# A change to a kernel

A Trainium2 kernel in raw Bass. Each change is traced through the code before it is run; then its result is given, and at the end why.

## The inputs

From the reference program:

~~~python
D_MODEL = 1024
BATCH = 1
SEQ = 512
DEPTH = 1
CTX_LEN = 256
GRID_W = 64
EPS = 1e-6
HEAD_DIM = 64
ROPE_THETA = 10000.0
ATT_HEADS = 8
ATT_KV_HEADS = 2
ATT_GROUP = ATT_HEADS // ATT_KV_HEADS
WINDOW = 128
ATT_BLOCK = 128
ATT_Q_W = ATT_HEADS * HEAD_DIM
ATT_KV_W = ATT_KV_HEADS * HEAD_DIM
SSM_HEADS = 8
SSM_HEAD_DIM = 64
SSM_INNER = SSM_HEADS * SSM_HEAD_DIM
SSM_GROUPS = 2
SSM_STATE = 64
SSM_CONV = 3
SSM_CHUNK = 128
SSM_BC_W = SSM_GROUPS * SSM_STATE
SSM_XBC_W = SSM_INNER + 2 * SSM_BC_W
DT_MIN = 0.001
DT_MAX = 0.1
FNET_GROUPS = 8
FNET_GROUP_DIM = 64
FNET_WIDTH = FNET_GROUPS * FNET_GROUP_DIM
SCONV_WIDTH = 512
SCONV_K = 3
N_BRANCHES = 4
BRANCH_W = 512
IN_SIZES = (ATT_Q_W, ATT_KV_W, ATT_KV_W, SSM_INNER, SSM_XBC_W, 2 * SSM_HEADS, FNET_WIDTH, 3 * SCONV_WIDTH)
IN_PROJ_W = sum(IN_SIZES)
N_EXPERTS = 32
N_EXPERT_GROUPS = 8
EXPERTS_PER_GROUP = N_EXPERTS // N_EXPERT_GROUPS
TOP_K = 2
D_EXPERT = 512
EXPERT_BLOCK = 128
~~~

The reference program's inputs, by name, type and shape:

~~~text
x: float32 [1, 512, 1024]
c: float32 [1, 1024]
ctx: float32 [1, 256, 1024]
c_ctx: float32 [1024]
norm1_w: float32 [1, 1024]
norm2_w: float32 [1, 1024]
w_ada: float32 [1, 1024, 6144]
b_ada: float32 [1, 6144]
w_in: float32 [1, 1024, 4112]
attn_sink: float32 [1, 8]
ssm_conv_w: float32 [1, 3, 768]
ssm_conv_b: float32 [1, 768]
ssm_dt_bias: float32 [1, 2, 8]
ssm_a_log: float32 [1, 2, 8]
ssm_d: float32 [1, 8]
ssm_norm_w: float32 [1, 512]
sconv_w: float32 [1, 3, 512]
w_gate: float32 [1, 1024, 4096]
b_gate: float32 [1, 4096]
w_branch: float32 [1, 4, 512, 1024]
w_o: float32 [1, 1024, 1024]
w_router: float32 [1024, 32]
router_bias: float32 [32]
moe_w1: float32 [1, 32, 1024, 512]
moe_w3: float32 [1, 32, 1024, 512]
moe_w2: float32 [1, 32, 512, 1024]
final_norm_w: float32 [1024]
~~~

## The kernel

This version passes the check below. Parts that the changes do not touch are left out, as marked.

~~~python
from contextlib import ExitStack
import numpy as np
import concourse.bass as bass
from concourse import mybir
F32 = mybir.dt.float32
FR = mybir.dt.float32r
I32 = mybir.dt.int32
U32 = mybir.dt.uint32
ALU = mybir.AluOpType
ACT = mybir.ActivationFunctionType
AX = mybir.AxisListType
P = 128
D, KD = 1024, 8
S, NCH = 512, 4
SC, NCC = 256, 2
EPS = 1e-6
NEG = -1.0e30
HD = 64
NE, NG, EPG = 32, 8, 4
BLK = 128
MAXU = 2 * S // BLK + NE - 1
SLOTS = 3
UNIT = 4096
TILE = 1024
RING, HI_RING = 5, 3
ROUNDS = MAXU // SLOTS
HALF = BLK // 2
NTAB = 2 * (MAXU + 3)
C_ID, C_LE, C_GE, C_LT, C_GT, C_ONE, C_PERM, C_BD, C_MASK = 0, 128, 256, 384, 512, 640, 768, 896, 1152
C_N = C_MASK + 7 * 128
Q_G1, Q_G2, Q_GF, Q_BADA, Q_BG, Q_CW, Q_CB, Q_SW, Q_SN, Q_C, Q_EPS, Q_EPS4, Q_ZERO, Q_IOTA, Q_DUMP, Q_DST = (
    0, 8, 16, 24, 72, 104, 122, 128, 140, 144, 160, 161, 162, 163, 164, 165)
Q_N = 173
R_DTB, R_ALOG, R_D, R_SINK, R_RB, R_IE, R_IG, R_IB, R_IH = 0, 16, 32, 40, 48, 80, 112, 120, 248
R_N = 376
MIX_ORDER = (3, 2, 0, 1)
# ... lines 37 to 40 left out
    def tile(*jobs):
        nonlocal t, macc
        t += [*jobs, ("macc", macc)]
        if macc > 4 and macc % 4 == 1:
            t += [("mod", macc // 4)]
        macc += 1
# ... lines 47 to 63 left out
    def attention():
        nonlocal att_step
        h, att_step = att_step, att_step + 1
        return ([("S", h)] * (h < 32) + [("T", h - 2)] * (2 <= h < 34) + [("O", h - 3)] * (3 <= h < 35))
# ... lines 68 to 75 left out
    def side():
        nonlocal point
        point += 1
        if point % 2 == 1 and att_step < 35:
            return attention()
        if ssm and (point % 2 == 0 or point % 4 == 3 or len(ssm) < 5):
            return [x for x in [ssm.pop(0)] if x]
        return []
# ... lines 84 to 93 left out
def tile_of(s):
    k = s[0]
    if k in ("xbc", "xbcc"):
        return "xbc", s[1]
    if k in ("k", "kc", "v", "vc"):
        return (k[0],)
    if k in ("fu", "q", "cg", "sx", "bg", "zk", "gate", "wo", "macc"):
        return s
    if k == "proj":
        return "branch", s[1], s[2] // 2
    return None
def is_split(x):
    return x[0] not in ("v", "macc", "branch")
def tile_order():
    steps, order, first, last = timeline(), [], {}, {}
    for i, s in enumerate(steps):
        x = tile_of(s)
        if x is not None:
            if x not in last:
                order.append(x)
                first[x] = i
            last[x] = s
    cut = [x for x in order if is_split(x)]
    need = dict(first)
# ... lines 118 to 120 left out
    for x in reversed(order):
        if x[0] != "macc":
            soonest = need[x] = min(need[x], soonest)
    return sorted(order, key=lambda x: need[x]), last
ROT3 = {"xbc", "xbcc", "k", "kc", "dt", "v", "vc", "fu", "q", "rot", "cg", "sx", "bg", "wo", "dtr"}
def bank_plan(steps):
# ... lines 127 to 171 left out
def head(h):
    blk, g, j = h // 8, (h // 4) % 2, h % 4
    if blk == 0:
        return blk, g, j, [0, 1, 4, 5], 3 * P
    keys = [4, 5] + [c for c in (blk - 1, blk, blk + 1) if c < NCH]
    return blk, g, j, keys, 0
def hd_index(h):
    return h // 4 % 2 * 4 + h % 4
def chunk_cols(c):
    return c * P if c < NCH else S + 2 + (c - NCH) * P
class Tally:
    def __init__(self, eng):
        self.eng, self.count, self.last = eng, {}, None
    def __call__(self, sem, value=None):
        n = self.count.get(sem.name, 0) + 1 if value is None else value
        self.count[sem.name] = n
        self.last = (sem, n)
        return sem, 1
    def settle(self):
        if self.last:
            self.eng.wait_ge(*self.last)
            self.last = None
def build(nc, xT, ctxT, adaw, stream, consts, cossin, dft, cols, rows, wdt, wrt, wa, wb, w2, h2d, ybuf, outT):
    ctx = ExitStack()
    BASE = 16512
    def at(name, off, shape, dt=F32):
        return nc.alloc_sbuf_tensor_at(name, shape, dt, offset=BASE + off)
# ... lines 199 to 217 left out
    V = at("V", 65536, [P, 2, NCH * 256])
    E = at("E", 65536, [P, 2, S])
# ... lines 220 to 224 left out
    PT = at("PT", 73728 + 7680, [P, 640])
# ... lines 226 to 247 left out
    H = at("H", 177344, [P, KD, S])
    CT = at("CT", 193728, [P, C_N])
    o = 193728 + C_N * 4
    def up(n):
        return (n + 31) // 32 * 32
    QC = at("QC", o, [P, Q_N]); o += up(Q_N * 4)
    RW = at("RW", o, [P, R_N]); o += up(R_N * 4)
    WDT = at("WDT", o, [P, KD, 16]); o += up(512)
# ... lines 256 to 277 left out
    WR = at("WR", m0, [P, KD, NE]); m0 += 1024
# ... lines 279 to 299 left out
    bpi = at("bpi", m0, [P, 2, 8], I32); m0 += 64
    tabd = at("tabd", m0, [P, NTAB], I32); m0 += up(NTAB * 4)
    tabt = at("tabt", m0, [P, NTAB], I32); m0 += up(NTAB * 4)
    idx = at("idx", m0, [P, 4], U32); m0 += 32
    xr = [at(f"xr{h}", m0 + 2048 * h, [P, S]) for h in range(2)]; m0 += 4096
    lgT = at("lgT", m0, [NE, S])
    onep = at("onep", m0 + 2048, [P, 8, BLK]); oneb = at("oneb", m0 + 6144, [P, 8, NTAB])
    xs_ = [at(f"xs_{h}", m0 + 2048 * h, [P, S]) for h in range(2)]; m0 += 4096
    ysb = [at(f"ysb{h}", m0 + 2048 * h, [P, S]) for h in range(2)]; m0 += 4096
    sg = [at(f"sg{h}", m0 + 1024 * h, [P, S // 2]) for h in range(2)]; m0 += 2048
    at_ = [at(f"at_{h}", m0 + 1024 * h, [P, S // 2]) for h in range(2)]; m0 += 2048
    assert m0 <= 177344, m0
    gat = at("gat", 0, [P, 2, NCH, D])
    fin = at("fin", 32768, [P, NCH, D])
    sq3 = at("sq3", 49152, [P, KD, S])
    x2 = at("x2", 98304, [P, KD, S])
    rs2 = at("rs2", 114688, [P, S])
    psum = ctx.enter_context(nc.psum_tensor("psum", [P, 8, 512], F32))
    def bk(b, n=1):
        return psum[:, b:b + n, :].rearrange("p b n -> p (b n)")
    steps = timeline()
    plan = bank_plan(steps)
    full = [ctx.enter_context(nc.semaphore(f"bank_full{i}")) for i in range(8)]
    empty = [ctx.enter_context(nc.semaphore(f"bank_read{i}")) for i in range(8)]
    def sem(name):
        return ctx.enter_context(nc.semaphore(name))
    x_in, c_in, const_in, cs_in, dft_in, small_in = map(sem, "x_in c_in const_in cs_in dft_in small_in".split())
    tile_in = [sem(f"tile_in{i}") for i in range(RING)]
    ada_tile = [sem(f"ada_tile{i}") for i in range(2)]
    ada_in = [sem(f"ada_in{i}") for i in range(4)]
    hi_ready, lo_ready, hhi_ready, hlo_ready, zk_done, mhi_ready, mlo_ready = map(
        sem, "hi_ready lo_ready hhi_ready hlo_ready zk_done mhi_ready mlo_ready".split())
    wdt_in, macc_ready, sum_ready = sem("wdt_in"), sem("macc_ready"), sem("sum_ready")
    x_again, wr_in = sem("x_again"), sem("wr_in")
    dve_c, act_c, pool_c = sem("dve_chain"), sem("act_chain"), sem("pool_chain")
    sq_ready, silu_e, sil_ready = map(sem, "sq_ready silu_e sil_ready".split())
    hm_ready, h_ready, padz = map(sem, "hm_ready h_ready padz".split())
    conv_done, tanh_done, xbc_ready, rope_ready = map(sem, "conv_done tanh_done xbc_ready rope_ready".split())
    dt_abs, dt_exp, dta_ready, ea_ready, wdd_ready, cds_ready = map(sem, "dt_abs dt_exp dta_ready ea_ready wdd_ready cds_ready".split())
    z_tanh, sc_ready = sem("z_tanh"), sem("sc_ready")
    smax_ready, exp_done, prob_ready = sem("smax_ready"), sem("exp_done"), sem("prob_ready")
    xdd_ready, am_ready, xd_ready = map(sem, "xdd_ready am_ready xd_ready".split())
    m_ready, gm_ready, y_done, ysq_done, ystd, ynorm_done = map(sem, "m_ready gm_ready y_done ysq_done ystd ynorm_done".split())
    gate_done, merge_done = sem("gate_done"), sem("merge_done")
    xt_full, xs_ready, h_full, sig_ready, a1_done, act_ready = [
        [sem(f"{name}{h}") for h in range(2)] for name in "xt_full xs_ready h_full sig_ready a1_done act_ready".split()]
    at_full, at_ready, y_full, y_read, y_out, y_left, xr_in = [
        [sem(f"{name}{h}") for h in range(2)] for name in "at_full at_ready y_full y_read y_out y_left xr_in".split()]
    w13_free, xr_zero, idx_used, gathers_out, rows_home = map(sem, "w13_free xr_zero idx_used gathers_out rows_home".split())
    idx_ready = [sem(f"idx_ready{q}") for q in range(4)]
    w_in = [[sem(f"w_in{j}_{k}") for k in range(3)] for j in range(SLOTS)]
    gat_in, h2_out, tab_ready = [sem(f"gat_in{c}") for c in range(NCH)], sem("h2_out"), sem("tab_ready")
    fin_ready, fT_full, x2_ready, sq3_ready, ssq3_full, std3, out_ready, out_done, lg_ready, slot_ready = map(
        sem, "fin_ready fT_full x2_ready sq3_ready ssq3_full std3 out_ready out_done lg_ready slot_ready".split())
    sq2_ready, ha_ready, sum2_ready, half_ready = map(sem, "sq2_ready ha_ready sum2_ready half_ready".split())
    dg_ready, swk_ready, rst_ready = map(sem, "dg_ready swk_ready rst_ready".split())
    rexp, asg_ready, bex_ready, route_done, h2t_done = map(sem, "rexp asg_ready bex_ready route_done h2t_done".split())
    order, last_use = tile_order()
    raw_index = {}
    for x in order:
        same = sum((y[0] == "macc") == (x[0] == "macc") for y in raw_index)
        raw_index[x] = same
    split_tiles = [x for x in order if is_split(x)]
    split_index = {x: i for i, x in enumerate(split_tiles)}
    split_at = {}
    for s_ in timeline():
        x_ = tile_of(s_)
        if x_ in split_index and x_ not in [tile_of(q_) for q_ in split_at]:
            if split_index[x_] + 2 < len(split_tiles):
                split_at[s_] = split_index[x_] + 2
    def place(x):
        return ada_ring[:, raw_index[x] % 2, :] if x[0] == "macc" else ring[:, raw_index[x] % RING, :]
    def hi_place(x):
        return ring_hi[:, split_index[x] % HI_RING, :]
    def lo_place(x):
        return ring_lo[:, raw_index[x] % RING, :]
    def arrived(eng, x):
        n = 2 if x[0] == "macc" else RING
        i = raw_index[x]
        eng.wait_ge((ada_tile if x[0] == "macc" else tile_in)[i % n], 16 * (i // n + 1))
    def released(eng, x):
        s = last_use[x]
        if s[0] == "macc":
            eng.wait_ge(macc_ready, s[1] + 1)
        elif s[0] == "zk" and s[1] < 3:
            eng.wait_ge(zk_done, s[1] + 1)
        else:
            job_full(eng, ("z", 3) if s[0] == "zk" else s)
    def job_full(eng, s):
        b, n = plan[s]
        eng.wait_ge(full[b], n)
    def job_read(eng, s):
        b, n = plan[s]
        eng.wait_ge(empty[b], n)
    def claim(eng, s):
        b, n = plan[s]
        if n > 1:
            eng.wait_ge(empty[b], n - 1)
        return b
# ... lines 399 to 404 left out
    def _(sp):
        sp.dma_start(QC[:, :], cols).then_inc(small_in, 16)
        sp.dma_start(RW[:, :], rows).then_inc(small_in, 16)
        sp.dma_start(ada[0][:, :], adaw[0]).then_inc(ada_in[0], 16)
# ... lines 409 to 414 left out
        sp.dma_start(WDT[:, :, :], wdt).then_inc(wdt_in, 16)
        rings = {True: [], False: []}
        for i, x in enumerate(order):
            ada_side = x[0] == "macc"
            before, n = rings[ada_side], 2 if ada_side else RING
            if len(before) >= n:
                released(sp, before[-n])
            elif ada_side:
                sp.wait_ge(hlo_ready, KD)
                job_full(sp, ("dtr", 0))
            before.append(x)
            j = raw_index[x] % n
            sp.dma_start(place(x), stream[i]).then_inc((ada_tile if ada_side else tile_in)[j], 16)
            if x == ("wo", 2):
                job_full(sp, ("gate", MIX_ORDER[-1], 7))
                job_full(sp, ("proj", MIX_ORDER[-1], 7))
                sp.dma_start(WR[:, :, :], wrt).then_inc(wr_in, 16)
                sp.dma_start(H[:, :, :], xT).then_inc(x_again, 16)
            if x == ("xbc", 0):
                sp.dma_start(cs[:, :, :], cossin).then_inc(cs_in, 16)
            if x == ("fu", 2):
                job_full(sp, ("kc",))
                sp.dma_start(dftm[:, :, :, :], dft).then_inc(dft_in, 16)
        for c in range(NCH):
            sp.wait_ge(h2t_done, c + 1)
            sp.dma_start(h2d[c * P:(c + 1) * P, :], h2t[:, c, :]).then_inc(h2_out, 16)
        job_full(sp, ("bexp",))
        sp.wait_ge(h2_out, 16 * NCH)
        sp.wait_ge(route_done, 2)
        nh = sp.value_load(nbk[0:1, 0:1], min_val=0, max_val=MAXU)
        n = sp.value_load(nbk[0:1, 1:2], min_val=1, max_val=MAXU)
        with sp.Fori(0, ROUNDS) as i:
            for j in range(SLOTS):
                u = i * SLOTS + j
                with sp.If(u < n):
                    e = sp.value_load(brow[0:1, bass.ds(u, 1)], min_val=0, max_val=NE - 1)
                    for k, w in enumerate((wa, wb, w2)):
                        if k < 2:
                            sp.wait_ge(w13_free, u + 1)
                        else:
                            sp.wait_ge(y_full[0], u + 1)
                        if k == 1:
                            sp.wait_ge(gathers_out, 1)
                        sp.dma_start(ering[:, j, k, :], w[bass.ds(e, 1), :, :].rearrange("a p n -> (a p) n")
                                     ).then_inc(w_in[j][k], 16)
        for h, last in enumerate((n, nh)):
            sp.wait_ge(y_left[h], last + 1)
            sp.sem_inc(rows_home, 1)
        for c in range(NCH):
            sp.dma_start(gat[:, :, c, :], ybuf.rearrange("(k c p) n -> p k c n", k=2, p=P)[:, :, c, :]
                         ).then_inc(gat_in[c], 16)
        for k in range(KD):
            sp.wait_ge(out_ready, k + 1)
            sp.dma_start(outT[:, k, :], x2[:, k, :]).then_inc(out_done, 16)
        sp.wait_ge(out_done, 16 * KD)
    @block.tensor
    def _(pe):
        def mm(out, lhsT, rhs, start, stop):
            return nc.tensor.matmul(out, lhsT, rhs, start=start, stop=stop)
        ID = CT[:, C_ID:C_ID + P]
        def three(out, w_hi, w_lo, h_hi, h_lo, start, stop):
            mm(out, w_hi, h_hi, start, False)
            mm(out, w_hi, h_lo, False, False)
            return mm(out, w_lo, h_hi, False, stop)
        def to_columns(u):
            job_read(pe, ("mr", u))
            if u == 0:
                pe.wait_ge(const_in, 16)
            for j in range(4):
                o = (4 * u + j) * 2
                ins = mm(bk(0)[:, o:o + 2], modrow[:, u, j * P:j * P + P], CT[0:2, C_ID:C_ID + 2], True, True)
            return ins
        def split_there(x):
            pe.wait_ge(hi_ready, split_index[x] + 1)
            pe.wait_ge(lo_ready, split_index[x] + 1)
        def project(s, cols, x, ctx_side):
            b = claim(pe, s)
            hi, lo = hi_place(x), lo_place(x)
            h_hi, h_lo = (hchi, hclo) if ctx_side else (Hhi, Hlo)
            for k in range(KD):
                ins = three(bk(b)[:, 0:cols], hi[:, k * P:k * P + P], lo[:, k * P:k * P + P], h_hi[:, k, :], h_lo[:, k, :],
                            k == 0, k == KD - 1)
            return ins.then_inc(full[b], 1)
        for s in steps:
            k0 = s[0]
            if k0 in ("ssq", "ssqc"):
                if k0 == "ssq":
                    pe.wait_ge(const_in, 16)
                b = claim(pe, s)
                pe.wait_ge(sum_ready, 1 if k0 == "ssq" else 2)
# ... lines 505 to 584 left out
            elif k0 == "dec":
                b = claim(pe, s)
                pe.wait_ge(dta_ready, 1)
                for c in range(6):
                    o = c * 48
                    for col, (m, r0, r1) in zip((0, 8, 16, 24, 32), ((C_LE, 0, 8), (C_GE, 8, 16), (C_GT, 0, 8),
                                                                     (C_LT, 8, 16), (C_ONE, 0, 16))):
                        ins = mm(bk(b)[:, o + col:o + col + r1 - r0], CT[:, m:m + P], dta[:, c, r0:r1], True, True)
                ins.then_inc(full[b], 1)
            elif k0 == "xtr":
# ... lines 595 to 675 left out
            elif k0 == "S":
                blk, g, j, keys, _ = head(s[1])
                b = claim(pe, s)
                if s[1] == 0:
                    pe.wait_ge(rope_ready, 5)
                    job_read(pe, ("kc",))
                rows_ = slice(g * 64, g * 64 + 64)
                for i, c in enumerate(keys):
                    rhs = kT[rows_, c * P:c * P + P] if c < NCH else kcT[rows_, (c - NCH) * P:(c - NCH) * P + P]
                    ins = mm(bk(b, 2)[:, i * P:i * P + P], qT[rows_, j, blk * P:blk * P + P], rhs, True, True)
                ins.then_inc(full[b], 1)
            elif k0 == "T":
# ... lines 688 to 704 left out
            elif k0 == "gate":
                split_there(s)
                project(s, S, s, False)
            elif k0 == "proj":
                n, d = s[1:]
# ... lines 710 to 784 left out
            elif k0 == "tab":
                b = claim(pe, s)
                pe.wait_ge(tab_ready, 1)
                for i in range(8):
                    ins = mm(bk(b)[:, 0:NTAB], onep[:, i, :], oneb[:, i, :], i == 0, i == 7)
                ins.then_inc(full[b], 1)
        XT, HB, AT, YB = [bk(0), bk(1)], [bk(2), bk(3)], [bk(4), bk(5)], [bk(6), bk(7)]
        def tokens_in(h, count):
            pe.wait_ge(xr_in[h], 16 * count)
            for q in range(4):
                ins = nc.tensor.transpose(XT[h][:, q * P:q * P + P], xr[h][:, q * P:q * P + P], ID)
            ins.then_inc(xt_full[h], 1)
        def up_and_gate(h, j, count, arrived_at):
            pe.wait_ge(xs_ready[h], count)
            for k in range(KD):
                if k % 4 == 0:
                    pe.wait_ge(w_in[j][k // 4], arrived_at)
                o = k % 4 * P + k // 4 * HALF
                for c in range(2):
                    w = (k % 4 * 2 + c) * S
                    ins = mm(HB[h][c * HALF:c * HALF + HALF, :], xs_[h][:, o:o + HALF], ering[:, j, k // 4, w:w + S],
                             k == 0, k == KD - 1)
            ins.then_inc(h_full[h], 1)
        def act_turn(h, count):
            pe.wait_ge(act_ready[h], count)
            for q in range(2):
                ins = nc.tensor.transpose(AT[h][:, q * P:q * P + P], sg[h][:, q * P:q * P + P], ID)
            ins.then_inc(at_full[h], 1)
        def down(h, j, count, arrived_at):
            pe.wait_ge(at_ready[h], count)
            pe.wait_ge(y_read[h], count)
            pe.wait_ge(w_in[j][2], arrived_at)
            for f in range(4):
                o = f % 2 * P + f // 2 * HALF
                for c in range(2):
# ... lines 820 to 822 left out
                    if h == 0 and f + c == 0:
                        ins.then_inc(w13_free, 1)
            ins.then_inc(y_full[h], 1)
        pe.sem_inc(w13_free, SLOTS)
        pe.sem_inc(y_full[0], SLOTS)
        for c in range(NCH):
            job_read(pe, ("h2tr", c))
# ... lines 830 to 866 left out
    def _(act):
        t = Tally(act)
        def A(out, in_, f, **kw):
            return nc.scalar.activation(out, in_, f, **kw)
        act.wait_ge(small_in, 32)
        A(sil[:, :], QC[:, Q_C:Q_C + 16], ACT.Exp, scale=-1.0).then_inc(*t(silu_e))
        A(ea[:, :], RW[:, R_ALOG:R_ALOG + 16], ACT.Exp).then_inc(*t(ea_ready))
        act.wait_ge(x_in, 16)
# ... lines 875 to 879 left out
        def split_hi(i):
            x = split_tiles[i]
            arrived(act, x)
            if i >= HI_RING:
                released(act, split_tiles[i - HI_RING])
            A(hi_place(x), place(x), ACT.Copy).then_inc(*t(hi_ready))
            t.settle()
        for s in steps:
# ... lines 888 to 891 left out
            if k0 in ("ssq", "ssqc"):
                b, _n = plan[s]
                job_full(act, s)
                n, out = (S, rsx) if k0 == "ssq" else (SC, rsc)
                A(out[:, :], bk(b)[:, 0:n], ACT.Sqrt, scale=1.0 / D, bias=QC[:, Q_EPS:Q_EPS + 1]).then_inc(*t(empty[b], plan[s][1]))
            elif k0 == "mr":
                b, _n = plan[s]
# ... lines 899 to 990 left out
            elif k0 == "S":
                h = s[1]
                W = len(head(h)[3]) * P
# ... lines 994 to 998 left out
            elif k0 == "T":
                h = s[1]
                b, _n = plan[s]
                W = len(head(h)[3]) * P
# ... lines 1003 to 1017 left out
            elif k0 == "ynorm":
# ... lines 1019 to 1022 left out
                act.wait_ge(ysq_done, NCH)
                A(yst[:, 4:8], yst[:, 0:4], ACT.Sqrt, scale=1.0 / S, bias=QC[:, Q_EPS4:Q_EPS4 + 1]).then_inc(*t(ystd))
            elif k0 == "gate":
                n, d = s[1:]
# ... lines 1027 to 1031 left out
                else:
                    job_read(act, ("z", 3))
                    act.wait_ge(half_ready, 1)
                A(gth[:, :], bk(b), ACT.Tanh, scale=0.5, bias=half[:, n * 8 + d:n * 8 + d + 1]).then_inc(*t(empty[b], plan[s][1]))
            elif k0 == "proj" and s[1] == MIX_ORDER[-1]:
                k = s[2]
                act.wait_ge(merge_done, 3 * KD + k + 1)
                A(mhi[:, k, :], merged[:, k, :], ACT.Copy).then_inc(*t(mhi_ready))
            elif k0 == "wo":
                d = s[1]
                job_read(act, s)
                A(sqs[:, d, :], H[:, d, :], ACT.Square).then_inc(*t(sq2_ready))
                A(hA[:, d, :], H[:, d, :], ACT.Copy, scale=A1[:, d, 1:2]).then_inc(*t(ha_ready))
            elif k0 == "srow":
                b, _n = plan[s]
                job_full(act, s)
                A(srow[:, :], bk(b, 2), ACT.Copy).then_inc(*t(empty[b], plan[s][1]))
            elif k0 == "ssq2":
                b, _n = plan[s]
                job_full(act, s)
                A(rst[:, 0, :], bk(b)[:, 0:8].rearrange("p (c t) -> p c t", t=2)[:, :, 0], ACT.Sqrt, scale=1.0 / D,
                  bias=QC[:, Q_EPS:Q_EPS + 1]).then_inc(*t(empty[b], plan[s][1]))
            elif k0 == "h2tr":
                b, _n = plan[s]
                job_full(act, s)
                act.wait_ge(rst_ready, 1)
                A(h2t[:, s[1], :], bk(b, 2), ACT.Copy, scale=rst[:, 1, s[1]:s[1] + 1]).then_inc(*t(empty[b], plan[s][1]))
            elif k0 == "rt":
                b, _n = plan[s]
                job_full(act, s)
                A(lgT[:, :], bk(b)[0:NE, :], ACT.Copy).then_inc(*t(empty[b], plan[s][1]))
            elif k0 == "rtt":
                act.wait_ge(lg_ready, 1)
                A(w32[:, :, :], lg[:, :, :], ACT.Exp, scale=-1.0).then_inc(*t(rexp))
        HB, AT, YB = [bk(2), bk(3)], [bk(4), bk(5)], [bk(6), bk(7)]
        def sigma(h, count):
            act.wait_ge(h_full[h], count)
            A(sg[h][:, :], HB[h][:, 0:S // 2], ACT.Sigmoid).then_inc(sig_ready[h], 1)
        def act_columns(h, count):
            act.wait_ge(at_full[h], count)
            A(at_[h][:, :], AT[h][:, 0:S // 2], ACT.Copy).then_inc(at_ready[h], 1)
        def rows_out(h, count, full_at):
            act.wait_ge(y_full[h], full_at)
            act.wait_ge(y_left[h], count)
            A(ysb[h][:, :], YB[h], ACT.Copy).then_inc(y_read[h], 1)
        for h in range(2):
            act.sem_inc(y_read[h], 1)
        sigma(0, 1)
        act.wait_ge(route_done, 2)
        nh = act.value_load(nbk[0:1, 0:1], min_val=0, max_val=MAXU)
        n = act.value_load(nbk[0:1, 1:2], min_val=1, max_val=MAXU)
        with act.Fori(0, ROUNDS) as i:
            for j in range(SLOTS):
                u = i * SLOTS + j
                with act.If(u < n):
                    act_columns(0, u + 1)
                    with act.If(u < nh):
                        sigma(1, u + 1)
                        act_columns(1, u + 1)
                    with act.If(u + 1 < n):
                        sigma(0, u + 2)
                    with act.If(u < nh):
                        rows_out(1, u + 1, u + 1)
                    rows_out(0, u + 1, u + 1 + SLOTS)
        for k in range(KD):
            act.wait_ge(x2_ready, k + 1)
            A(sq3[:, k, :], x2[:, k, :], ACT.Square).then_inc(sq3_ready, 1)
        act.wait_ge(ssq3_full, 1)
        A(rs2[:, :], bk(2), ACT.Sqrt, scale=1.0 / D, bias=QC[:, Q_EPS:Q_EPS + 1]).then_inc(std3, 1)
    @block.vector
    def _(v):
        t = Tally(v)
        V_ = nc.vector
        def link(ins):
            ins.then_inc(*t(dve_c))
            t.settle()
        def TT(out, a, b, op):
            return V_.tensor_tensor(out, a, b, op)
        v.wait_ge(small_in, 32)
        V_.tensor_scalar(half[:, :], QC[:, Q_BG:Q_BG + 56], 0.5, None, ALU.mult).then_inc(*t(half_ready))
        v.wait_ge(silu_e, 1)
        link(V_.tensor_scalar(sil[:, :], sil[:, :], 1.0, None, ALU.add))
        link(V_.reciprocal(sil[:, :], sil[:, :]))
        TT(sil[:, :], sil[:, :], QC[:, Q_C:Q_C + 16], ALU.mult).then_inc(*t(sil_ready))
        def merge_lo(k):
            v.wait_ge(mhi_ready, k + 1)
            TT(mlo[:, k, :], merged[:, k, :], mhi[:, k, :].bitcast(F32), ALU.subtract).then_inc(*t(mlo_ready))
        def split_lo(i):
            x = split_tiles[i]
            v.wait_ge(hi_ready, i + 1)
            TT(lo_place(x), place(x), hi_place(x).bitcast(F32), ALU.subtract).then_inc(*t(lo_ready))
            t.settle()
        def conv(x, w, a, n):
            link(V_.scalar_tensor_tensor(a, x[:, 1:1 + n], w[1], a, ALU.mult, ALU.add))
            return V_.scalar_tensor_tensor(a, x[:, 2:2 + n], w[2], a, ALU.mult, ALU.add)
        def xbc_finish(m):
            v.wait_ge(tanh_done, m + 1)
            V_.scalar_tensor_tensor(xbcT[:, m, :], th[:, m % 2, 0:770], 1.0, acc[:, m % 2, 0:770], ALU.add,
                                    ALU.mult).then_inc(*t(xbc_ready))
        def norm_probs(h):
            W = len(head(h)[3]) * P
            v.wait_ge(exp_done, 2 * h + 2)
            link(TT(amx[:, h, 4:5], amx[:, h, 2:3], amx[:, h, 3:4], ALU.add))
            link(V_.reciprocal(amx[:, h, 5:6], amx[:, h, 4:5]))
            V_.tensor_scalar(sc[:, h % 3, 0:W], sc[:, h % 3, 0:W], amx[:, h, 5:6], None, ALU.mult).then_inc(*t(prob_ready))
        def hb(ap, n):
            return ap.unsqueeze(2).to_broadcast([P, ap.shape[1], n])
        for first, last in ((0, KD), (KD, KD + NCH)):
            v.wait_ge(sq_ready, first + 1)
            for k in range(first + 1, last):
                v.wait_ge(sq_ready, k + 1)
                ins = TT(sq[:, first, :], sq[:, first, :], sq[:, k, :], ALU.add)
                if k < last - 1:
                    link(ins)
            ins.then_inc(*t(sum_ready))
            t.settle()
        for s in steps:
# ... lines 1149 to 1168 left out
            elif s == ("mod", 0):
                job_full(v, s)
                TT(mods[:, 0:16, :], bk(b)[:, 0:32].rearrange("p (j w) -> p j w", w=2),
                   hb(QC[:, Q_BADA:Q_BADA + 16], 2), ALU.add).then_inc(*t(empty[b], plan[s][1]))
                job_read(v, s)
                link(V_.scalar_tensor_tensor(A1[:, :, :], mods[:, 8:16, :], 1.0, hb(QC[:, Q_G1:Q_G1 + 8], 2),
                                             ALU.add, ALU.mult))
                for k in range(KD):
# ... lines 1177 to 1207 left out
            elif k0 == "mod":
                job_full(v, s)
                o = 16 + 4 * (s[1] - 1)
                TT(mods[:, o:o + 4, :], bk(b)[:, 0:8].rearrange("p (j w) -> p j w", w=2),
                   hb(QC[:, Q_BADA + o:Q_BADA + o + 4], 2), ALU.add).then_inc(*t(empty[b], plan[s][1]))
            elif k0 == "xbcc":
                m = s[1]
# ... lines 1215 to 1224 left out
            elif k0 == "dt":
                job_full(v, s)
                T_ = [dts[:, i, :] for i in range(8)]
# ... lines 1228 to 1248 left out
            elif k0 == "dec":
                job_read(v, s)
                TT(wdd[:, :, :], dtv[:, :, :], dec[:, :, 16:32], ALU.mult).then_inc(*t(wdd_ready))
                for g in range(2):
                    r = slice(g * 64, g * 64 + 64)
                    for d in range(2):
                        V_.tensor_copy(cds[r, :, d, :], dec[r, :, 32 + d * 8 + g * 4:36 + d * 8 + g * 4]).then_inc(*t(cds_ready))
# ... lines 1256 to 1263 left out
            elif k0 == "sx":
# ... lines 1265 to 1269 left out
                if m < 2:
                    link(V_.memset(pads[:, m % 2, 1 + S:2 + S], 0.0))
                w = [QC[:, Q_SW + q * 4 + m:Q_SW + q * 4 + m + 1] for q in range(3)]
                x, a = pads[:, m % 2, :], acc[:, m % 2, 0:S]
                link(V_.tensor_scalar(a, x[:, 0:S], w[0], None, ALU.mult))
# ... lines 1275 to 1286 left out
            elif k0 == "S":
                h = s[1]
                keys, mo = head(h)[3:]
                W = len(keys) * P
# ... lines 1291 to 1304 left out
            elif k0 == "O":
                h = s[1]
                blk, g, j = head(h)[:3]
                r = slice(g * 64, g * 64 + 64)
                job_full(v, s)
                V_.tensor_copy(attT[r, j, blk * P:blk * P + P], bk(b)[r, 0:P]).then_inc(*t(empty[b], plan[s][1]))
# ... lines 1311 to 1364 left out
            elif k0 == "ytr":
                c = s[1]
                job_full(v, s)
                TT(ssmT[:, :, c * P:c * P + P], bk(b).rearrange("p (m n) -> p m n", m=4),
                   hb(QC[:, Q_SN:Q_SN + 4], P), ALU.mult).then_inc(*t(empty[b], plan[s][1]))
            elif k0 == "proj":
                n, d = s[1:]
# ... lines 1372 to 1383 left out
            elif k0 == "wo":
                d = s[1]
                if d == 0:
                    link(V_.tensor_scalar(A1[:, :, 0], mods[:, 16:24, 0], 0.5, None, ALU.mult))
                    merge_lo(KD - 1)
                    link(V_.scalar_tensor_tensor(A1[:, :, 1], mods[:, 32:40, 0], 1.0, QC[:, Q_G2:Q_G2 + 8], ALU.add,
                                                 ALU.mult))
                    v.wait_ge(x_again, 16)
# ... lines 1392 to 1420 left out
                def first_max(out, x, iota, tmp, sm):
                    n = x.shape[2]
                    link(V_.tensor_reduce(sm, x, AX.X, ALU.max))
                    link(TT(tmp, x, sm.unsqueeze(2).to_broadcast([P, NCH, n]), ALU.is_equal))
                    link(V_.scalar_tensor_tensor(tmp, tmp, -1000.0, iota.unsqueeze(1).to_broadcast([P, NCH, n]),
                                                 ALU.mult, ALU.add))
                    link(V_.tensor_reduce(sm, tmp, AX.X, ALU.min))
                    link(TT(out, tmp, sm.unsqueeze(2).to_broadcast([P, NCH, n]), ALU.is_equal))
# ... lines 1429 to 1432 left out
                def flat(x):
                    return x.rearrange("p c g -> p (c g)").unsqueeze(2).to_broadcast([P, NCH * 8, 4])
# ... lines 1435 to 1447 left out
            elif k0 == "cnt":
                job_full(v, s)
                C = cnt
# ... lines 1451 to 1458 left out
                link(V_.tensor_tensor_scan(ucat[:, 1, :], ucat[:, 0, :], ucat[:, 3, :], 0.0, ALU.add, ALU.add))
                link(V_.tensor_scalar(bex[:, :], ucat[:, 1, :], QC[:, Q_IOTA:Q_IOTA + 1], None, ALU.is_le))
                V_.tensor_reduce(bec[:, 0:1], bex[:, :], AX.X, ALU.add).then_inc(*t(bex_ready))
                link(TT(ucat[:, 2, :], ucat[:, 1, :], ucat[:, 0, :], ALU.subtract))
# ... lines 1463 to 1465 left out
                def each(x):
                    return x.unsqueeze(1).to_broadcast([P, NCH, NE])
# ... lines 1468 to 1481 left out
                link(TT(onep[:, :, :], RW[:, R_IH:R_IH + BLK].unsqueeze(1).to_broadcast([P, 8, BLK]), hb(bpf[:, 0], BLK),
                        ALU.is_equal))
                link(TT(oneb[:, :, :], RW[:, R_IB:R_IB + NTAB].unsqueeze(1).to_broadcast([P, 8, NTAB]),
                        hb(bpf[:, 1], NTAB), ALU.is_equal))
                TT(oneb[:, :, :], oneb[:, :, :], hb(QC[:, Q_DST:Q_DST + 8], NTAB), ALU.mult).then_inc(*t(tab_ready))
            elif k0 == "bexp":
                job_full(v, s)
# ... lines 1489 to 1491 left out
            elif k0 == "tab":
                job_full(v, s)
                link(V_.tensor_scalar(tabd[:, :], bk(b)[:, 0:NTAB], QC[:, Q_DUMP:Q_DUMP + 1], None, ALU.add))
                V_.tensor_scalar(tabt[:, :], tabd[:, :], 4 * S + 2 * S - 1, None, ALU.bitwise_and).then_inc(*t(slot_ready))
        XT, HB = [bk(0), bk(1)], [bk(2), bk(3)]
        def token_columns(h, count):
            v.wait_ge(xt_full[h], count)
            V_.tensor_copy(xs_[h][:, :], XT[h]).then_inc(xs_ready[h], 1)
        def silu_times(h, count):
            v.wait_ge(sig_ready[h], count)
            TT(sg[h][:, :], sg[h][:, :], HB[h][:, 0:S // 2], ALU.mult).then_inc(a1_done[h], 1)
            v.wait_ge(a1_done[h], count)
            TT(sg[h][:, :], sg[h][:, :], HB[h][:, S // 2:S], ALU.mult).then_inc(act_ready[h], 1)
        token_columns(0, 1)
# ... lines 1506 to 1531 left out
        for k in range(KD):
            if k == 0:
                v.wait_ge(sq3_ready, KD)
            V_.scalar_tensor_tensor(x2[:, k, :], x2[:, k, :], QC[:, Q_GF + k:Q_GF + k + 1], rs2[:, :], ALU.mult,
                                    ALU.mult).then_inc(out_ready, 1)
    @block.gpsimd
    def _(g_):
        t = Tally(g_)
        G_ = nc.gpsimd
        def hb(ap, n):
            return ap.unsqueeze(2).to_broadcast([P, ap.shape[1], n])
        seg_i = 0
        for s in steps:
            k0 = s[0]
            t.settle()
            if k0 == "st":
                d, k = s[1:]
                c = st_chunk[d][k]
                if s == ("st", 0, 0):
                    g_.wait_ge(wdd_ready, 1)
                    job_read(g_, ("z", 3))
                else:
                    job_full(g_, st_prev[s])
                job_read(g_, ("xtr", c))
                G_.tensor_tensor(xdd[:, :].rearrange("p (h n) -> p h n", h=8),
                                 xs[:, c, :].rearrange("p (h n) -> p h n", h=8),
                                 hb(wdd[:, c, d * 8:d * 8 + 8], HD), ALU.mult).then_inc(*t(xdd_ready))
            elif k0 == "seg":
                c, g, d = s[1:]
                if (c, g) == (0, 0):
                    job_full(g_, ("F", 3))
                    g_.wait_ge(rope_ready, 5)
                else:
                    job_full(g_, ("seg", (2 * c + g - 1) // 2, (2 * c + g - 1) % 2, d))
                m = C_LE if d == 0 else C_GE
                G_.tensor_tensor(Am[:, d, :].rearrange("p (h n) -> p h n", h=4),
                                 CT[:, m:m + P].unsqueeze(1).to_broadcast([P, 4, P]),
                                 hb(dta[:, c, d * 8 + g * 4:d * 8 + g * 4 + 4], P), ALU.mult).then_inc(*t(am_ready))
                if g == 0:
                    if c:
                        job_full(g_, ("y", c - 1, 1))
                    G_.tensor_tensor(xd[:, d, :].rearrange("p (h n) -> p h n", h=8),
                                     xs[:, c, :].rearrange("p (h n) -> p h n", h=8),
                                     hb(dtv[:, c, d * 8:d * 8 + 8], HD), ALU.mult).then_inc(*t(xd_ready))
        for c in range(NCH):
            job_read(g_, ("h2tr", c))
            job_read(g_, ("srow",))
            G_.tensor_tensor(h2t[:, c, :], h2t[:, c, :], srow[:, :], ALU.add).then_inc(*t(h2t_done))
        t.settle()
        g_.wait_ge(merge_done, 32)
        for h in range(2):
            g_.sem_inc(y_left[h], 1)
            G_.memset(xr[h][:, :], 0.0).then_inc(*t(xr_zero))
        t.settle()
        token_half = h2d.rearrange("s (a n) -> (s a) n", a=2)
        row_half = ybuf.rearrange("s (a n) -> (s a) n", a=2)
        def gather(h, col, count):
            G_.tensor_copy(idx[:, h:h + 1], tabt[:, col]).then_inc(idx_ready[h], 1)
            g_.wait_ge(idx_ready[h], count)
            g_.sem_inc(idx_used, 1)
            G_.indirect_dma_start(out=xr[h][:, :], out_offset=None, in_=token_half,
                                  in_offset=bass.IndirectOffsetOnAxis(ap=idx[:, h:h + 1], axis=0),
                                  bounds_check=2 * S - 1, oob_is_err=False).then_inc(xr_in[h], 16)
        def scatter(h, col, count):
            G_.tensor_copy(idx[:, 2 + h:3 + h], tabd[:, col]).then_inc(idx_ready[2 + h], 1)
            g_.wait_ge(idx_ready[2 + h], count)
            g_.wait_ge(y_read[h], count + 1)
            g_.sem_inc(idx_used, 1)
            G_.indirect_dma_start(out=row_half, in_=ysb[h][:, :], in_offset=None,
                                  out_offset=bass.IndirectOffsetOnAxis(ap=idx[:, 2 + h:3 + h], axis=0),
                                  bounds_check=4 * S - 1, oob_is_err=False).then_inc(y_out[h], 16)
            g_.wait_ge(y_out[h], 16 * count)
            g_.sem_inc(y_left[h], 1)
        g_.wait_ge(slot_ready, 1)
        g_.wait_ge(h2_out, 16 * NCH)
        for h in range(2):
            gather(h, slice(h, h + 1), 1)
        g_.sem_inc(gathers_out, 1)
        for h in range(2):
            g_.wait_ge(xt_full[h], 1)
            gather(h, slice(2 + h, 3 + h), 2)
        g_.wait_ge(xt_full[0], 2)
        gather(0, slice(4, 5), 3)
        g_.wait_ge(route_done, 2)
        nh = g_.value_load(nbk[0:1, 0:1], min_val=0, max_val=MAXU)
        n = g_.value_load(nbk[0:1, 1:2], min_val=1, max_val=MAXU)
        with g_.Fori(0, ROUNDS) as i:
            for j in range(SLOTS):
                u = i * SLOTS + j
                with g_.If(u < n):
                    with g_.If(u < nh):
                        g_.wait_ge(xt_full[1], u + 2)
                        gather(1, bass.ds(u * 2 + 5, 1), u + 3)
                    with g_.If(u + 1 < n):
                        g_.wait_ge(xt_full[0], u + 3)
                        gather(0, bass.ds(u * 2 + 6, 1), u + 4)
                    with g_.If(u < nh):
                        scatter(1, bass.ds(u * 2 + 1, 1), u + 1)
                    scatter(0, bass.ds(u * 2, 1), u + 1)
    ctx.close()
def constants():
    p, f = np.arange(P)[:, None], np.arange(P)[None, :]
    perm = np.zeros((P, P))
    for m in range(P):
        if m % HD < HD // 2:
            perm[m + HD // 2, m] = -1.0
        else:
            perm[m - HD // 2, m] = 1.0
    same = p // HD == f // HD
    w = 2 * np.pi * ((p % HD) * (f % HD) % HD) / HD
    prev = np.where(f >= p, 0.0, NEG)
    nxt = np.where(f <= p, 0.0, NEG)
    z = np.zeros((P, P))
    pack = [np.eye(P), p <= f, p >= f, p < f, p > f, np.ones((P, P)), perm, same * np.cos(w), same * np.sin(w),
            z, z, prev, z, nxt, z, z]
    consts = np.concatenate([np.asarray(x, np.float32) for x in pack], axis=1)
    t = np.arange(S)
    ang = 2 * np.pi * (t[:, None] * t[None, :] % S) / S
    nrm = 1.0 / np.sqrt(S * HD)
    dft = np.stack([np.cos(ang) * nrm, -np.sin(ang) * nrm]).astype(np.float32)
    dft = np.ascontiguousarray(dft.reshape(2, NCH, P, S).transpose(2, 0, 1, 3))
    pairs = HD // 4
    inv = np.float32(10000.0) ** (-np.arange(pairs, dtype=np.float32) / np.float32(pairs))
    row, col = (t // 64).astype(np.float32), (t % 64).astype(np.float32)
    a = np.concatenate([row[:, None] * inv, col[:, None] * inv], axis=1).astype(np.float32).T
    a = a[np.arange(P) % 32]
    cossin = np.ascontiguousarray(np.stack([np.cos(a), np.sin(a)], axis=1).astype(np.float32))
    return consts, cossin, dft
def kernel(**inputs):
    import numpy as _np
    import concourse.bacc as _bacc
    from concourse import mybir as _mybir
    from concourse.bass_utils import run_bass_kernel_spmd as _run
    a = {k: _np.asarray(v) for k, v in inputs.items()}
    def chan(x, n):
        return x.reshape(n, P, -1).transpose(1, 0, 2)
    xT = chan(a["x"][0].T, KD)
    ctxT = chan(a["ctx"][0].T, KD)
    w_in = a["w_in"][0]
    cut = _np.cumsum([0, 512, 128, 128, 512, 768, 16, 512, 1536])
    q, k, v, z, xbc, dt, fu, su = [w_in[:, cut[i]:cut[i + 1]] for i in range(8)]
    q = q.reshape(D, 2, 4, HD).transpose(0, 2, 1, 3).reshape(D, 512)
    in_tiles = {"xbc": xbc, "k": k, "v": v, "fu": fu, "q": q, "z": z}
    wo, wg = a["w_o"][0], a["w_gate"][0]
    def units(w):
        n = w.shape[1] // S
        return w.reshape(KD, P, n, S).transpose(2, 1, 0, 3).reshape(n, P, UNIT)
# ... lines 1679 to 1699 left out
    stream = _np.stack([tile(x) for x in tile_order()[0]])
    def col(x):
        return x.reshape(-1, P).T
    consts, cossin, dft = constants()
    cv = _np.stack([a["c"][0], a["c_ctx"]], axis=1)
    cols = _np.concatenate([
        col(a["norm1_w"][0]), col(a["norm2_w"][0]), col(a["final_norm_w"]), col(a["b_ada"][0]), col(a["b_gate"][0]),
        col(a["ssm_conv_w"][0]), col(a["ssm_conv_b"][0]), col(a["sconv_w"][0]), col(a["ssm_norm_w"][0]),
        chan(cv, KD).reshape(P, 16), _np.full((P, 1), EPS, _np.float32), _np.full((P, 1), 4 * EPS, _np.float32),
        _np.zeros((P, 1), _np.float32), _np.arange(P, dtype=_np.float32)[:, None],
        4 * S + (_np.arange(P) // HALF).astype(_np.float32)[:, None],
        2 * _np.arange(P, dtype=_np.float32)[:, None] + 2 * P * _np.arange(8, dtype=_np.float32) - 4 * S], axis=1)
    rows = _np.concatenate([
        a["ssm_dt_bias"][0].reshape(-1), a["ssm_a_log"][0].reshape(-1), a["ssm_d"][0], a["attn_sink"][0],
# ... lines 1714 to 1717 left out
    w1, w3 = [a[x][0].reshape(NE, 2, 4, P, 2, S // 2).transpose(0, 1, 3, 2, 4, 5) for x in ("moe_w1", "moe_w3")]
    w13 = _np.stack([w1, w3], axis=5).reshape(NE, 2, P, UNIT)
    ins = {"xT": xT, "ctxT": ctxT, "adaw": ada[:4], "stream": stream, "consts": consts, "cossin": cossin, "dft": dft, "cols": cols,
           "rows": rows, "wdt": chan(dt, KD), "wrt": chan(a["w_router"], KD), "wa": w13[:, 0], "wb": w13[:, 1], "w2": w2}
    ins = {"in_" + k: _np.ascontiguousarray(v) for k, v in ins.items()}
    nc = _bacc.Bacc("TRN2", target_bir_lowering=False, num_devices=1)
    aps = {k[3:]: nc.dram_tensor(k, list(v.shape), _mybir.dt.from_np(v.dtype), kind="ExternalInput").ap()
           for k, v in ins.items()}
    aps["ybuf"] = nc.dram_tensor("expert_rows", [2 * S, D], _mybir.dt.float32, kind="Internal").ap()
    aps["h2d"] = nc.dram_tensor("token_rows", [S, D], _mybir.dt.float32, kind="Internal").ap()
    aps["outT"] = nc.dram_tensor("outT", [P, KD, S], _mybir.dt.float32, kind="ExternalOutput").ap()
# ... lines 1729 to 1733 left out
~~~

## The check

Each version is built for the chip and then run in the instruction-level simulator with its race detector on. The run must end, and the outputs must be finite and agree with the reference within bounds. A version can fail by a data race, a semaphore race, a deadlock, NaN or inf, wrong values, a read of memory that it has not written, or a refusal by the build. The simulator fills memory that was never written with NaN and refuses most reads of bytes that still belong to an earlier tile.

## Change 1, to the kernel above

~~~diff
--- before.py
+++ after.py
@@ -343,8 +343,8 @@
     gate_done, merge_done = sem("gate_done"), sem("merge_done")
     xt_full, xs_ready, h_full, sig_ready, a1_done, act_ready = [
         [sem(f"{name}{h}") for h in range(2)] for name in "xt_full xs_ready h_full sig_ready a1_done act_ready".split()]
-    at_full, at_ready, y_full, y_read, y_out, y_left, xr_in = [
-        [sem(f"{name}{h}") for h in range(2)] for name in "at_full at_ready y_full y_read y_out y_left xr_in".split()]
+    at_full, at_ready, y_full, y_read, y_out, xr_in = [
+        [sem(f"{name}{h}") for h in range(2)] for name in "at_full at_ready y_full y_read y_out xr_in".split()]
     w13_free, xr_zero, idx_used, gathers_out, rows_home = map(sem, "w13_free xr_zero idx_used gathers_out rows_home".split())
     idx_ready = [sem(f"idx_ready{q}") for q in range(4)]
     w_in = [[sem(f"w_in{j}_{k}") for k in range(3)] for j in range(SLOTS)]
@@ -458,7 +458,7 @@
                         sp.dma_start(ering[:, j, k, :], w[bass.ds(e, 1), :, :].rearrange("a p n -> (a p) n")
                                      ).then_inc(w_in[j][k], 16)
         for h, last in enumerate((n, nh)):
-            sp.wait_ge(y_left[h], last + 1)
+            sp.wait_ge(y_out[h], last * 16 + 16)
             sp.sem_inc(rows_home, 1)
         for c in range(NCH):
             sp.dma_start(gat[:, :, c, :], ybuf.rearrange("(k c p) n -> p k c n", k=2, p=P)[:, :, c, :]
@@ -1072,7 +1072,7 @@
             A(at_[h][:, :], AT[h][:, 0:S // 2], ACT.Copy).then_inc(at_ready[h], 1)
         def rows_out(h, count, full_at):
             act.wait_ge(y_full[h], full_at)
-            act.wait_ge(y_left[h], count)
+            act.wait_ge(y_out[h], 16 * count)
             A(ysb[h][:, :], YB[h], ACT.Copy).then_inc(y_read[h], 1)
         for h in range(2):
             act.sem_inc(y_read[h], 1)
@@ -1580,7 +1580,6 @@
         t.settle()
         g_.wait_ge(merge_done, 32)
         for h in range(2):
-            g_.sem_inc(y_left[h], 1)
             G_.memset(xr[h][:, :], 0.0).then_inc(*t(xr_zero))
         t.settle()
         token_half = h2d.rearrange("s (a n) -> (s a) n", a=2)
@@ -1595,13 +1594,10 @@
         def scatter(h, col, count):
             G_.tensor_copy(idx[:, 2 + h:3 + h], tabd[:, col]).then_inc(idx_ready[2 + h], 1)
             g_.wait_ge(idx_ready[2 + h], count)
-            g_.wait_ge(y_read[h], count + 1)
             g_.sem_inc(idx_used, 1)
             G_.indirect_dma_start(out=row_half, in_=ysb[h][:, :], in_offset=None,
                                   out_offset=bass.IndirectOffsetOnAxis(ap=idx[:, 2 + h:3 + h], axis=0),
                                   bounds_check=4 * S - 1, oob_is_err=False).then_inc(y_out[h], 16)
-            g_.wait_ge(y_out[h], 16 * count)
-            g_.sem_inc(y_left[h], 1)
         g_.wait_ge(slot_ready, 1)
         g_.wait_ge(h2_out, 16 * NCH)
         for h in range(2):
@@ -1612,6 +1608,8 @@
             gather(h, slice(2 + h, 3 + h), 2)
         g_.wait_ge(xt_full[0], 2)
         gather(0, slice(4, 5), 3)
+        for h in range(2):
+            scatter(h, slice(NTAB - 1, NTAB), 1)
         g_.wait_ge(route_done, 2)
         nh = g_.value_load(nbk[0:1, 0:1], min_val=0, max_val=MAXU)
         n = g_.value_load(nbk[0:1, 1:2], min_val=1, max_val=MAXU)
@@ -1626,8 +1624,10 @@
                         g_.wait_ge(xt_full[0], u + 3)
                         gather(0, bass.ds(u * 2 + 6, 1), u + 4)
                     with g_.If(u < nh):
-                        scatter(1, bass.ds(u * 2 + 1, 1), u + 1)
-                    scatter(0, bass.ds(u * 2, 1), u + 1)
+                        g_.wait_ge(y_read[1], u + 2)
+                        scatter(1, bass.ds(u * 2 + 1, 1), u + 2)
+                    g_.wait_ge(y_read[0], u + 2)
+                    scatter(0, bass.ds(u * 2, 1), u + 2)
     ctx.close()
 def constants():
     p, f = np.arange(P)[:, None], np.arange(P)[None, :]
~~~

### Trace

1. Hunks in order.
   - Semaphore list: `y_left` goes; `y_out`, `xr_in` and the rest stay.
   - SP: the wait before `rows_home` becomes `y_out[h] >= last * 16 + 16`.
   - ACT `rows_out`: the wait before writing `ysb[h]` becomes `y_out[h] >= 16 * count`.
   - Pool set-up: the two increments of `y_left` go.
   - Pool `scatter`: the wait on `y_read[h]` and, after the DMA, the wait on `y_out[h]` and the increment go.
   - Pool prologue: two new calls, `scatter(h, slice(NTAB - 1, NTAB), 1)`, touch `idx[:, 2:4]`, `tabd`, `ysb`, `ybuf`, `y_out`.
   - Pool loop: `y_read[h] >= u + 2` now stands before each `scatter`, whose count is `u + 2`.

2. Where do the prologue scatters write? MAXU = 2*512/128 + 31 = 39 and NTAB = 2*(39+3) = 84, so the column is 83. Loop scatters use columns `u * 2` and `u * 2 + 1` with u at most 38, so 77 at most. Column 83 would be half 1 of unit 41, which does not exist. An unassigned entry of `tabd` is 0 plus Q_DUMP, which is `4 * S + p // HALF`, 2048 or 2049. `bounds_check=4 * S - 1` is 2047 with `oob_is_err=False`, so every row is dropped and `ybuf` is untouched. The builder of `bpf` is left out, but 39 units is the bound that the kernel itself sets.

3. What do they read? `ysb[h]` has no write by that name before the prologue, since `rows_out` waits for these very DMAs. The addresses settle it. With m the value of `m0` at `lgT`: `onep` covers m+2048 to m+6144 (8*128*4 = 4096 bytes) and `oneb` m+6144 to m+8832 (8*84*4 = 2688). `xs_` takes m to m+4096, `ysb0` m+4096 to m+6144, `ysb1` m+6144 to m+8192. So `ysb0` is exactly the second half of `onep`, and `ysb1` lies within `oneb`. Both were fully written by DVE with finite equality flags or products with `Q_DST`. Even if dropped rows are fetched, no unwritten byte is read.

4. Is that read ordered with those writes? DVE links `onep` and the first `oneb` write, then increments `tab_ready` on the last. PE waits for it before the `tab` matmuls; DVE's `job_full` follows, then `slot_ready`. Pool executes `g_.wait_ge(slot_ready, 1)` before the prologue. `tabd` is linked before the instruction that carries `slot_ready`, so it is covered too. Later `token_columns` writes only `xs_`, and `sg` starts at m+8192. The next writer of the `ysb` bytes is ACT, behind `y_out[h] >= 16`.

5. Semaphore values for half 0. `y_out` starts at 0; the prologue DMA gives 16. `rows_out(0, 1, ...)` waits for 16, writes, and raises `y_read[0]` from 1 (`act.sem_inc(y_read[h], 1)`) to 2. Pool at u=0 waits for 2 and scatters; `y_out` becomes 32. At u=1 ACT waits for 32, `y_read` becomes 3 and Pool waits for 3. At u=n-1 ACT waits for 16n, Pool for n+1, and `y_out` ends at 16(n+1). SP waits for `n * 16 + 16`. Half 1 runs the same with nh, and `enumerate((n, nh))` matches the halves.

6. Can two DMAs on one `y_out[h]` be in flight, so that partial increments meet a wait? The Trainium skill's page on DMA warns that two in-flight DMAs sharing a semaphore can fill each other's count. Here scatter u+1 of half h needs `y_read[h]`, which ACT raises only after seeing the full count for the previous scatter. There is one DMA per semaphore at a time, the prologue one included. The count 16 cannot be met by mixed increments.

7. Can `idx[:, 2 + h]` be overwritten while the previous scatter reads it? The removed Pool wait used to prevent this. The new order puts `g_.wait_ge(y_read[0], u + 2)` before the call, hence before `G_.tensor_copy(idx[...])`. That value implies `y_out[0] >= 16 * (u + 1)`, so the earlier DMA has finished. `idx_ready[2 + h]` counts 1 in the prologue and u+2 in the loop, matching one increment per call. Gathers use columns 0 and 1, whose waits are untouched.

8. Can ACT overwrite `ysb[h]` under a running scatter? `rows_out` count u+1 waits for 16(u+1), the completion of the previous scatter of that half. That closes it without Pool's relay.

9. Could the loop stall? The prologue scatters stand before Pool's wait on `route_done` and need only earlier tables. ACT's `rows_out(1, 1, ...)` needs 16 from them; nothing in that chain needs ACT's `rows_out`. In the loop ACT writes half 1 before half 0, and Pool awaits them in that order. Skipped halves are skipped on both by `u < nh`. `16 * count` with a loop register has the form of `pe.wait_ge(xr_in[h], 16 * count)`.

10. The remaining loss is order between halves. Formerly `scatter(1)` completed before `scatter(0)` was issued. Now scatter(1,u) and scatter(0,u) can be in flight together, as can scatter(0,u) and scatter(1,u+1). Both name the whole `row_half` as output. The DMA page of the Trainium skill says that two DMAs, even on one engine, have no order of completion. Do they hit the same row? The table is a one-hot sum giving each slot its own token and choice, a destination row below 2048; slots of different halves hold different assignments, and empty slots are dropped. The rows written are therefore disjoint, so far as the printed routing shows. The two prologue scatters write no row. A detector that charged each scatter with the entire `ybuf` would object; the printed lines do not settle that.

11. The read back by SP takes `ybuf` only after both final counts, so every scatter has landed by then.

12. Weighing: values, waits, index reuse and the early `ysb` read close. The riskiest new access is the pair of concurrent scatters into `ybuf`, closed by distinct destinations in `tabd` and by the 2047 bound for dump slots. The forecast is that the version should pass, with a data race over `ybuf` as the main alternative.

Verdict before the run: it passes the check (chance of passing: 66 in 100).

### Result

The version read memory that it had not written, or went out of bounds.

~~~text
RuntimeError: Attempt to read data for sbuf tensor ysb0_163 (id: 120) accessed memory that's potentially conflicting with
  - onep_159 (line 198, 
~~~

## Trying a fix

The message refuses a read of `ysb0_163` because its bytes still belong to `onep_159`; "line 198" stands in the entry for `onep`, and the text is cut after it. With m the offset of `lgT`, `onep` covers m+2048 to m+6144 and `ysb0` m+4096 to m+6144. DVE writes `onep` for the `tab` job. The new `scatter(h, slice(NTAB - 1, NTAB), 1)` then reads `ysb[h]`, while the only writer of it, ACT's `rows_out`, waits for `y_out[h] >= 16` from that same DMA. Dropping every row does not remove the source read. `ysb1` has the same slip over `oneb`. Both tiles need a completed write after `slot_ready` and before the prologue DMA. Pool is the place, since it already holds that wait and issues the DMA.

~~~diff
--- before.py
+++ after.py
@@ -1610,4 +1610,6 @@
         gather(0, slice(4, 5), 3)
         for h in range(2):
+            G_.memset(ysb[h][:, :], 0.0).then_inc(*t(xr_zero))
+            t.settle()
             scatter(h, slice(NTAB - 1, NTAB), 1)
         g_.wait_ge(route_done, 2)
~~~

Each `memset` takes over the whole of `ysb[h]` after `slot_ready`, so after the reads of `onep` and `oneb`. The tally raises `xr_zero` to 3 and 4, and `t.settle()` waits before each DMA. ACT's first write stays behind `y_out[h] >= 16`. No space is added. The main risk is a race that this fault hid: scatters of the two halves may be in flight together, each naming all of `row_half`. Chance of passing: 66 in 100.

The patched version passed the check.

The run confirms that writing both `ysb` tiles first lets the prologue scatters through, and that no race over `ybuf` is reported on this run; the patched version was not run on a chip. The patch meets the check's rule with two real writes and keeps `y_left` out, and the halves may still overlap. If the prologue rows are all dropped, as the printed lines suggest, the zeros reach no output, so for a chip the patch changes no result and only quiets the check. It gives up none of the change. The message names `ysb0` only; the `ysb1` overlap was mended in the same patch, so no run shows its refusal by itself.

## Why change 1 failed

The deciding rule is in the check's stated text: most reads of bytes that still belong to an earlier tile are refused. Under this check, an SBUF source must as a rule be last written under its own name before a DMA reads it, whatever becomes of the rows at the destination.

Before the change, Pool's `g_.sem_inc(y_left[h], 1)` let ACT write `ysb[h]` first, and `g_.wait_ge(y_read[h], count + 1)` in `scatter` held each DMA until that write was done.

A chip would likely be unharmed (not run). The stale bytes are finite, their writes are ordered before `slot_ready`, and 39 units use columns up to 77 only, so column 83 should hold 2048 or 2049, above the bound 2047. The builder of `bpf` is not printed.

The trace in hindsight. Step 3 had the fact and drew the wrong conclusion. It found that "`ysb0` is exactly the second half of `onep`" and that no write by the name `ysb` precedes the prologue, then closed with "no unwritten byte is read". It took any written byte to be readable under any name, though the check's own text also refuses most reads of bytes that "still belong to an earlier tile". Step 4 then proved an order in time, which does not change whose bytes they are.

Step 12 therefore wrongly counted the early `ysb` read as closed and placed the main risk in the two halves' scatters running together. The patched version still lets them overlap, since each loop scatter waits only on its own half's `y_read`, and it passed; that settles nothing for the chip. The byte sums and semaphore values of steps 3 and 5 recount correctly.

To carry over. When a read is added, such as a dummy DMA that primes a semaphore, check that its source was written under that same name before the read; under this check, most reads of bytes left by an overlapping earlier buffer are refused, even if they are finite and every destination row is dropped.
